# A change to a kernel

A Trainium2 kernel in Tile. Each change is traced through the code before it is run; then its result is given, and at the end why.

## The inputs

From the reference program:

~~~python
D_MODEL = 2048
BATCH = 1
SEQ = 1024
DEPTH = 1
DEC_BATCH = 1
DEC_SEQ = 512
PAST_LEN = 128
N_META = 16
MIX_WIDTH = D_MODEL
F_GROUPS = 4
F_GROUP_DIM = 128
F_WIDTH = F_GROUPS * F_GROUP_DIM
MLA_HEADS = 8
Q_LORA = 768
KV_LORA = 512
QK_NOPE = 128
QK_ROPE = 64
V_HEAD = 128
MLA_WIDTH = MLA_HEADS * V_HEAD
ROPE_THETA = 10000.0
DIFF_HEADS = 4
DIFF_QK = 64
DIFF_V = 2 * DIFF_QK
DIFF_WIDTH = DIFF_HEADS * DIFF_V
REL_BUCKETS = 32
REL_MAX_DIST = 128
Q_BLOCK = 128
NORM_EPS = 1e-6
IN_SIZES = [F_WIDTH, Q_LORA, KV_LORA, QK_ROPE,
            DIFF_HEADS * 2 * DIFF_QK, DIFF_HEADS * 2 * DIFF_QK, DIFF_WIDTH, MIX_WIDTH]
IN_WIDTH = sum(IN_SIZES)
IN_SPLITS = [int(v) for v in np.cumsum(IN_SIZES[:-1])]
kernel_name = 'hybrid_fnet_mla_diffattn_encoder'
_drawn_inputs = setup_inputs
def setup_inputs(seed: int = 0) -> dict:
    key = jax.random.key(seed)
    ks = jax.random.split(key, 20)
    nrm = jax.random.normal
    f32 = jnp.float32
    return {
        'x_prompt': nrm(ks[0], (BATCH, SEQ, D_MODEL), f32),
        'x_sample': nrm(ks[1], (DEC_BATCH, DEC_SEQ, D_MODEL), f32),
        'meta_tokens': nrm(ks[2], (N_META, D_MODEL), f32),
        'rel_bias': 0.1 * nrm(ks[3], (REL_BUCKETS, DIFF_HEADS), f32),
        'final_norm': 1.0 + 0.01 * nrm(ks[4], (D_MODEL,), f32),
        'norm_w': 1.0 + 0.01 * nrm(ks[5], (DEPTH, D_MODEL), f32),
        'w_in': nrm(ks[6], (DEPTH, D_MODEL, IN_WIDTH), f32) * D_MODEL ** -0.5,
        'w_fmix': nrm(ks[7], (DEPTH, F_GROUPS, F_GROUP_DIM, F_GROUP_DIM), f32) * F_GROUP_DIM ** -0.5,
        'q_norm': 1.0 + 0.01 * nrm(ks[8], (DEPTH, Q_LORA), f32),
        'w_uq': nrm(ks[9], (DEPTH, Q_LORA, MLA_HEADS * (QK_NOPE + QK_ROPE)), f32) * Q_LORA ** -0.5,
        'kv_norm': 1.0 + 0.01 * nrm(ks[10], (DEPTH, KV_LORA), f32),
        'w_ukv': nrm(ks[11], (DEPTH, KV_LORA, MLA_HEADS * (QK_NOPE + V_HEAD)), f32) * KV_LORA ** -0.5,
        'lam_q1': 0.1 * nrm(ks[12], (DEPTH, DIFF_QK), f32),
        'lam_k1': 0.1 * nrm(ks[13], (DEPTH, DIFF_QK), f32),
        'lam_q2': 0.1 * nrm(ks[14], (DEPTH, DIFF_QK), f32),
        'lam_k2': 0.1 * nrm(ks[15], (DEPTH, DIFF_QK), f32),
        'diff_norm': 1.0 + 0.01 * nrm(ks[16], (DEPTH, DIFF_V), f32),
        'w_o': nrm(ks[17], (DEPTH, MIX_WIDTH, D_MODEL), f32) * MIX_WIDTH ** -0.5,
    }
def setup_inputs(seed=0):
    import zlib
    import numpy as np
    out = dict(_drawn_inputs(seed))
    spreads = {}
    factors = {'rel_bias': 12.562,
     'final_norm': 187.014,
     'norm_w': 8.0,
     'q_norm': 28.314,
     'kv_norm': 30.299,
     'lam_q1': 3.529,
     'lam_q2': 200.0,
     'diff_norm': 200.0}
    for name, (base, spread) in spreads.items():
        noise = np.random.default_rng([zlib.crc32(name.encode()), seed]).standard_normal(out[name].shape)
        drawn = base * np.exp(spread * noise) if base else spread * noise
        out[name] = __import__('jax').numpy.asarray(drawn.astype(out[name].dtype))
    for name, factor in factors.items():
        out[name] = (out[name] * factor).astype(out[name].dtype)
    return out
~~~

## The kernel

This version passes the check below. Parts that the changes do not touch are left out, as marked.

~~~python
import math
import numpy as np
import concourse.bass as bass
from concourse import mybir
from concourse.masks import make_identity
F32 = mybir.dt.float32
F32R = mybir.dt.float32r
AF = mybir.ActivationFunctionType
ALU = mybir.AluOpType
AX = mybir.AxisListType
PSUM = bass.MemoryType.PSUM
DRAM = bass.MemoryType.DRAM
P = 128
D = 2048
NM = 16
KD = D // P
MLA_H = 8
DIFF_H = 4
MLA_SCALE = 1.0 / math.sqrt(192.0)
# ... lines 20 to 22 left out
KINDS = [("cq", 6, False), ("ckv", 4, True), ("kr", 1, True), ("uf", 4, True),
         ("kd", 4, True), ("vd", 4, True), ("qd", 4, False), ("gate", 16, False)]
BLOCK0 = {}
_n = 0
for _name, _c, _m in KINDS:
    BLOCK0[_name] = _n
# ... lines 29 to 41 stand in the diff
        if self.meta:
            return ap[:, 0:self.s]
# ... lines 44 to 52 stand in the diff
        self.nc = tc.nc
        self.ins = ins
        self.outs = outs
        self.scr = [{}, {}]
        self.uid = 0
    def nm(self, s):
        self.uid += 1
        return f"{s}_{self.uid}"
    def t(self, pool, shape, tag, dt=F32, bufs=None):
        kw = {} if bufs is None else {"bufs": bufs}
        return pool.tile(shape, dt, tag=tag, name=self.nm(tag), **kw)
    def split(self, hi, lo, src, scale=None):
        nc = self.nc
        if scale is None:
            nc.scalar.copy(hi, src)
            nc.vector.tensor_tensor(lo, src, hi.bitcast(F32), ALU.subtract)
        else:
            nc.scalar.activation(hi, src, AF.Copy, scale=scale)
            nc.vector.scalar_tensor_tensor(lo, src, scale, hi.bitcast(F32), ALU.mult, ALU.subtract)
    def rms_bcast(self, sp, pp, acc, n, denom, eps, rb, tag="T"):
# ... lines 73 to 75 left out
        ps = self.t(pp, [P, 512], tag, bufs=2)
        for c in range(m):
            nc.tensor.matmul(ps[0:ch, c:c + 1], acc[:, c * ch:(c + 1) * ch], self.ones, start=True, stop=True)
        v = self.t(sp, [P, 16], "rc")
        nc.vector.tensor_scalar(v[0:ch, 0:m], ps[0:ch, 0:m], 1.0 / denom, eps, ALU.mult, ALU.add)
        r = self.t(sp, [P, 16], "rc")
        nc.gpsimd.tensor_tensor(r[0:ch, 0:m], v[0:ch, 0:m], self.mhalf[0:ch, 0:m], ALU.pow)
        for c0 in range(0, m, 4):
            k = min(4, m - c0)
            pb = self.t(pp, [P, 512], tag, bufs=2)
            for c in range(k):
                nc.tensor.transpose(pb[:, c * ch:(c + 1) * ch],
                                    r[0:ch, c0 + c:c0 + c + 1].broadcast_to([ch, P]), self.ident[0:ch, 0:ch])
            nc.scalar.copy(rb[:, c0 * ch:(c0 + k) * ch], pb[:, 0:k * ch])
    def consts(self, cp):
        nc = self.nc
        self.ident = self.t(cp, [P, P], "ident")
# ... lines 93 to 98 stand in the diff
        nc.sync.dma_start(self.vecs, self.ins["vecs"])
        self.g_in = self.vecs[:, 0:16]
        self.g_q = self.vecs[:, 16:22]
        self.g_kv = self.vecs[:, 22:26]
        self.g_out = self.vecs[:, 27:43]
        self.g_d = self.t(cp, [P, 1], "g_d")
        nc.vector.tensor_scalar(self.g_d, self.vecs[:, 26:27], 1.0 - LAM_INIT, 0.5, ALU.mult, ALU.mult)
        lv = self.t(cp, [P, 4, 64], "lv")
        nc.sync.dma_start(lv, self.ins["lamv"].rearrange("a b -> (a b)").unsqueeze(0).broadcast_to([P, 256]).rearrange("p (a b) -> p a b", a=4))
        lp = self.t(cp, [P, 2, 64], "lp")
        nc.vector.tensor_tensor(lp, lv[:, 0:2, :], lv[:, 2:4, :], ALU.mult)
        ls = self.t(cp, [P, 2], "ls")
        nc.vector.tensor_reduce(ls, lp, AX.X, ALU.add)
        le = self.t(cp, [P, 2], "le")
        nc.scalar.activation(le, ls, AF.Exp)
        ld = self.t(cp, [P, 1], "ld")
        nc.vector.tensor_tensor(ld, le[:, 0:1], le[:, 1:2], ALU.subtract)
        self.nlam = self.t(cp, [P, 1], "nlam")
        nc.vector.tensor_scalar(self.nlam, ld, LAM_INIT, -1.0, ALU.add, ALU.mult)
    def scratch(self, dp):
        for g in (G1, G2):
            s = self.scr[g.i]
            nk = 1040 if g.meta else 512
            for name, c, m in KINDS:
                for b in range(c):
                    s[name, b] = self.t(dp, [P, nk if m else g.nq], f"{name}{b}_{g.i}")
            for h in range(MLA_H):
                s["qn", h] = self.t(dp, [P, g.nq], f"qn{h}_{g.i}")
                s["kn", h] = self.t(dp, [P, nk], f"kn{h}_{g.i}")
                s["vm", h] = self.t(dp, [P, nk], f"vm{h}_{g.i}")
            for h in range(MLA_H // 2):
                s["qr", h] = self.t(dp, [P, g.nq], f"qr{h}_{g.i}")
# ... lines 131 to 150 stand in the diff
            return [(ps, 0, 512)], ps
        ps = self.t(pp, [P, 3, 512], "A")
        if n == 1040:
            lst = [(ps[:, 0, 0:348], 0, 348), (ps[:, 1, 0:346], 348, 346), (ps[:, 2, 0:346], 694, 346)]
        else:
            lst = [(ps[:, j, 0:512], 512 * j, 512) for j in range(2)]
        return lst, ps
    def evac(self, dst, lst, rb, off):
        nc = self.nc
        for ps, c, n in lst:
            nc.vector.tensor_tensor(dst[:, c:c + n], ps, rb[:, off + c:off + c + n], ALU.mult)
    def inproj(self, g, xp, wp, sp, pp):
        nc = self.nc
        s = self.scr[g.i]
        one = not g.meta
        n = 1040 if g.meta else 512
        t0 = 0 if g.meta else 1040
        xh = [self.t(xp, [P, n], f"xh{k}", F32R, 1) for k in range(KD)]
# ... lines 169 to 193 stand in the diff
                    if b == 0:
                        sacc = self.t(sp, [P, n], "ssq", bufs=1)
                        nc.scalar.activation(sacc[:, 0:nn], st[:, 0:nn], AF.Square)
                    else:
                        sq = self.t(sp, [P, n], "tmp")
                        nc.scalar.activation(sq[:, 0:nn], st[:, 0:nn], AF.Square)
                        nc.gpsimd.tensor_tensor(sacc[:, 0:nn], sacc[:, 0:nn], sq[:, 0:nn], ALU.add)
                    nc.sync.dma_start(s[name, b], st[:, 0:nn])
                elif name == "gate":
                    th = self.t(sp, [P, n], "tmp")
                    nc.scalar.activation(th[:, 0:nn], st[:, 0:nn], AF.Tanh, scale=0.5)
                    nc.vector.scalar_tensor_tensor(th[:, 0:nn], th[:, 0:nn], 1.0, st[:, 0:nn], ALU.add, ALU.mult)
                    nc.sync.dma_start(s[name, b], th[:, 0:nn])
                elif name == "kr":
                    rt = self.rope_tab(sp, nn, NM if one else 0)
                    ro = self.rope(sp, st, nn, n, rt)
                    nc.sync.dma_start(s[name, b], ro[:, 0:nn])
                else:
                    nc.sync.dma_start(s[name, b], st[:, 0:nn])
            if sacc is not None:
                r2 = self.t(sp, [P, n], "rb2", bufs=1)
                self.rms_bcast(sp, pp, sacc, nn, cnt * 128.0, 1e-6, r2, "A" if one else "T")
                s["r", name] = self.t(self.dp, [P, nn], f"r{name}_{g.i}")
                nc.sync.dma_start(s["r", name], r2[:, 0:nn])
    def rope_tab(self, sp, n, pos0):
        tabs = []
        for j in range(2):
            tb = self.t(sp, [P, n], f"rope{j}", bufs=1)
            self.nc.sync.dma_start(tb, self.ins["rope"][:, j, pos0:pos0 + n])
            tabs.append(tb)
        return tabs
    def rope(self, sp, a, nn, n, tabs):
        nc = self.nc
        sw = self.t(sp, [P, n], "tmp")
        for i, j in enumerate((32, 0, 96, 64)):
            nc.scalar.copy(sw[32 * i:32 * i + 32, 0:nn], a[j:j + 32, 0:nn])
        nc.vector.tensor_tensor(sw[:, 0:nn], sw[:, 0:nn], tabs[1], ALU.mult)
        ro = self.t(sp, [P, n], "tmp")
# ... lines 232 to 272 stand in the diff
        for gi, c, c0, n in parts:
            src = self.scr[gi][name, b]
            if rows is None:
                nc.sync.dma_start(dst[:, c:c + n], src[:, c0:c0 + n])
            else:
                for j in range(2):
                    nc.sync.dma_start(dst[64 * j:64 * j + 64, c:c + n], src[rows:rows + 64, c0:c0 + n])
    def fourier(self, g, sp, pp):
# ... lines 281 to 283 left out
        S = g.s
        R = g.fr * g.fch
        norm = 0.5 / math.sqrt(S * 128.0)
        ft = self.ins[f"fft{g.i}"]
        tabs = []
        for j in range(2):
            tb = self.t(sp, [g.fr, g.fch, 2, h], f"ft{j}", F32R, 1)
            nc.gpsimd.dma_start(tb, ft[j])
            tabs.append(tb)
        cs = self.t(sp, [P, 2, P], "cs", bufs=1)
        nc.sync.dma_start(cs, self.ins["dft"])
        for gi in range(4):
            u = self.t(sp, [P, S], "fu")
            self.load_keys(u, g, "uf", gi)
            wm = self.t(sp, [P, P], "fw")
            nc.sync.dma_start(wm, self.ins["wfmix"][gi])
            ab_ps = self.t(pp, [P, 512], "T", bufs=2)
            for j in range(2):
# ... lines 302 to 316 stand in the diff
                nc.vector.tensor_tensor(x[:, 1:h], u[:, 1:h], u[:, S - 1:h:-1], op)
                if R > h + 1:
                    nc.vector.memset(x[:, h + 1:R], 0.0)
                if j == 0:
# ... lines 321 to 328 stand in the diff
                    for c in range(k):
                        nc.tensor.matmul(ps[0:g.fr, c * P:(c + 1) * P], x[:, (c0 + c) * g.fr:(c0 + c + 1) * g.fr],
# ... lines 331 to 346 stand in the diff
            nc.vector.tensor_tensor(yt, yt, gt, ALU.mult)
            nc.sync.dma_start(s["y", gi], yt)
    def values(self, g, ap, pp, name, b):
        nc = self.nc
        raw = self.t(ap, [P, g.s], "raw")
        self.load_keys(raw, g, name, b)
        v96 = self.t(ap, [P, 3, 32], "v96")
        nc.vector.tensor_copy(v96, raw[:, 0:32].unsqueeze(1).broadcast_to([P, 3, 32]))
        vh = self.t(ap, [g.kc, g.nkc, P], "vh", F32R)
        vl = self.t(ap, [g.kc, g.nkc, P], "vl", F32R)
        vt = self.t(ap, [96, P], "vt", F32R)
        for c0 in range(0, g.nkc, 4):
            ps = self.t(pp, [P, 4, P], "T", bufs=2)
            for c in range(4):
                a = 32 + (c0 + c) * g.kc
                nc.tensor.transpose(ps[0:g.kc, c, :], raw[:, a:a + g.kc], self.ident)
            self.split(vh[:, c0:c0 + 4, :], vl[:, c0:c0 + 4, :], ps[0:g.kc])
        ps = self.t(pp, [P, 4, P], "T", bufs=2)
        nc.tensor.transpose(ps[0:96, 0, :], v96.rearrange("p a b -> p (a b)"), self.ident)
        nc.scalar.copy(vt, ps[0:96, 0, :])
        nc.vector.tensor_tensor(vt[32:64], ps[32:64, 0, :], vt[32:64].bitcast(F32), ALU.subtract)
        return vh, vl, vt
    def pv(self, g, ap, pp, pns, v, out):
# ... lines 370 to 389 stand in the diff
        for c in range(g.nkc):
            nc.tensor.matmul(out, vh[:, c, :], ph[:, c, :], start=(c == 0), stop=False)
            nc.tensor.matmul(out, vh[:, c, :], pl[:, c, :], start=False, stop=False)
            nc.tensor.matmul(out, vl[:, c, :], ph[:, c, :], start=False, stop=False)
        nc.tensor.matmul(out, vt, pt, start=False, stop=True)
    def mla(self, g, ap, pp):
# ... lines 396 to 402 stand in the diff
        nc.scalar.copy(kr, raw)
        nc.vector.tensor_tensor(kr[64:128], raw[64:128], kr[64:128].bitcast(F32), ALU.subtract)
        for h in range(MLA_H):
            raw = self.t(ap, [P, S], "raw")
            self.load_keys(raw, g, "kn", h)
            kh = self.t(ap, [P, S], "kh", F32R)
            kl = self.t(ap, [P, S], "kl", F32R)
            self.split(kh, kl, raw)
            v = self.values(g, ap, pp, "vm", h)
            for q0 in range(0, g.nq, 256):
                qraw = self.t(ap, [P, 2, 256], "qraw", bufs=1)
                nc.sync.dma_start(qraw[:, 0, :], s["qn", h][:, q0:q0 + 256])
                r0 = 64 * (h % 2)
                for j in range(2):
                    nc.sync.dma_start(qraw[64 * j:64 * j + 64, 1, :], s["qr", h // 2][r0:r0 + 64, q0:q0 + 256])
                qh = self.t(ap, [P, 2, 256], "qh", F32R)
                ql = self.t(ap, [P, 2, 256], "ql", F32R)
                self.split(qh, ql, qraw)
                gt = self.t(ap, [P, 256], "gt")
                nc.sync.dma_start(gt, s["gate", 4 + h][:, q0:q0 + 256])
# ... lines 423 to 448 stand in the diff
                nc.vector.tensor_tensor(yt, o[:, 0:256], gt, ALU.mult)
                nc.sync.dma_start(s["y", 4 + h][:, q0:q0 + 256], yt)
    def bias_vectors(self, sp, pp):
        nc = self.nc
        rb = self.t(sp, [32, DIFF_H], "relb", bufs=1)
        nc.sync.dma_start(rb, self.ins["relb"])
        for c in range(4):
            oh = self.t(sp, [32, 516], "oh")
            nc.sync.dma_start(oh, self.ins["onehot"][:, c * 516:(c + 1) * 516])
            st = self.t(sp, [DIFF_H, 516], "bv")
            for c2 in range(2):
                ps = self.t(pp, [P, 512], "T", bufs=2)
                nc.tensor.matmul(ps[0:DIFF_H, 0:258], rb, oh[:, c2 * 258:(c2 + 1) * 258], start=True, stop=True)
                nc.scalar.copy(st[:, c2 * 258:(c2 + 1) * 258], ps[0:DIFF_H, 0:258])
            nc.sync.dma_start(self.bvec[:, c * 516:(c + 1) * 516], st)
    def diff(self, g, ap, pp):
# ... lines 465 to 471 stand in the diff
            base = self.bvec[h:h + 1, 0:1]
            src = bass.AP(base.tensor, base.offset - g.nq - 15 - DELTA0, [[1, P], [1, width]])
            nc.sync.dma_start(bt, src)
            ks = []
            for sub in range(2):
                raw = self.t(ap, [P, S], "raw")
                self.load_keys(raw, g, "kd", h, 64 * sub)
                k2 = self.t(ap, [P, S], f"kd{sub}", F32R, 1)
                nc.scalar.copy(k2, raw)
                nc.vector.tensor_tensor(k2[64:128], raw[64:128], k2[64:128].bitcast(F32), ALU.subtract)
                ks.append(k2)
            v = self.values(g, ap, pp, "vd", h)
            for q0 in range(0, g.nq, 256):
                qraw = self.t(ap, [P, 2, 256], "qraw", bufs=1)
# ... lines 486 to 491 left out
                self.split(qh, ql, qraw[:, :, ::-1])
                gt = self.t(ap, [P, 256], "gt")
                nc.sync.dma_start(gt, s["gate", 12 + h][:, q0:q0 + 256])
                pns = []
                for j in range(2):
                    sl = slice(j * P, (j + 1) * P)
                    b0 = g.nq - 256 - q0 + j * P
# ... lines 499 to 510 stand in the diff
                        nc.scalar.activation(pe, pe, AF.Exp, bias=st[:, 2 + sub:3 + sub], scale=0.125,
                                             accum_out=st[:, 4 + sub:5 + sub])
                        pes.append(pe)
# ... lines 514 to 527 stand in the diff
                nc.scalar.activation(sq, o[:, 0:256], AF.Square)
                og = self.t(ap, [P, 256], "og")
                nc.vector.scalar_tensor_tensor(og, o[:, 0:256], self.g_d, gt[:, ::-1], ALU.mult, ALU.mult)
                rb = self.t(ap, [P, 256], "rbd", bufs=1)
                self.rms_bcast(ap, pp, sq, 256, 128.0, 1e-5, rb)
                yt = self.t(ap, [P, 256], "yt")
                nc.vector.tensor_tensor(yt[:, ::-1], og, rb, ALU.mult)
                nc.sync.dma_start(s["y", 12 + h][:, q0:q0 + 256], yt)
    def outproj(self, units, yp, wp, sp, pp):
        nc = self.nc
        for g, c0 in units:
            s = self.scr[g.i]
            x0 = NM + c0 if g.meta else 1040
# ... lines 541 to 550 stand in the diff
                nc.sync.dma_start(r, self.ins["xt"][d * P:(d + 1) * P, x0:x0 + 512])
                ps = self.t(pp, [P, 512], "A")
                self.project(wp, [(ps, 0, 512)], yh, yl, 0, self.ins["wo"][d], 16, 4)
                nc.vector.tensor_tensor(r, r, ps, ALU.add)
# ... lines 555 to 565 stand in the diff
                nc.sync.dma_start(self.outs[g.i][d * P:(d + 1) * P, c0:c0 + 512], res[d])
    def run(self):
        tc = self.tc
        def pool(name, bufs=2, **kw):
            if "space" not in kw:
                kw["reuse_waits"] = "tile"
            return tc.tile_pool(name=name, bufs=bufs, **kw)
        with pool("dram", 1, space=DRAM) as dp, pool("const", 1) as cp:
# ... lines 574 to 605 stand in the diff
    r = ((b + 0x7FF + ((b >> 12) & 1)) & 0xFFFFF000).astype(np.uint32)
    hi = r.view(np.float32)
    return hi, (a - hi).astype(np.float32)
def _constants():
    c = {}
# ... lines 611 to 613 left out
    c["rope"] = np.stack([np.concatenate([cos] * 4), np.concatenate([-sin, sin, -sin, sin])], 1)
# ... lines 615 to 617 left out
    for g in (G1, G2):
        s = np.arange(g.fr * g.fch)
        t = np.arange(1, g.half + 1)
        th = 2.0 * np.pi * ((s[:, None] * t[None, :]) % g.s) / g.s
        tabs = []
        for f in (np.cos, np.sin):
            tab = f(th)
            tab[g.half + 1:] = 0.0
            hl = np.stack(_hilo(tab), 1)
# ... lines 627 to 638 left out
def _layout(i):
    a = {}
    meta, xp, xs = (np.asarray(i[k]) for k in ("meta_tokens", "x_prompt", "x_sample"))
# ... lines 642 to 644 left out
    for name, c, _ in KINDS:
# ... lines 646 to 651 left out
    rope = [192 * h + 128 + j for h in range(8) for j in range(64)]
    a["wuq"] = _blocks(np.asarray(i["w_uq"])[0], nope + rope, 6)
    a["wukv"] = _blocks(np.asarray(i["w_ukv"])[0], list(range(2048)), 4)
    a["wo"] = _blocks(np.asarray(i["w_o"])[0], list(range(2048)), 16)
    a["wfmix"] = np.ascontiguousarray(np.asarray(i["w_fmix"])[0])
    vec = [np.asarray(i[k])[0].reshape(-1, 128) for k in ("norm_w", "q_norm", "kv_norm", "diff_norm")]
    vec.append(np.asarray(i["final_norm"]).reshape(-1, 128))
# ... lines 659 to 662 left out
    return a
def build(shapes):
    import concourse.bacc as _bacc
    import concourse.tile as _tile
    nc = _bacc.Bacc("TRN2", target_bir_lowering=False, num_devices=1)
# ... lines 668 to 674 stand in the diff
    from concourse.bass_utils import run_bass_kernel_spmd as _run
    arrays = _layout(inputs)
    nc = build({k: v.shape for k, v in arrays.items()})
    r = _run(nc, [{f"in_{k}_dram": v for k, v in arrays.items()}], core_ids=[0])
    return tuple(np.ascontiguousarray(r.results[0][f"out_{n}_dram"].T)[None] for n in range(2))
~~~

## The check

Each version is built for the chip and then run in the instruction-level simulator with its race detector on. The run must end, and the outputs must be finite and agree with the reference within bounds. A version can fail by a data race, a semaphore race, a deadlock, NaN or inf, wrong values, a read of memory that it has not written, or a refusal by the build. The simulator fills memory that was never written with NaN and refuses most reads of bytes that still belong to an earlier tile. Tile gives a tile its slot at its first write; tiles of one tag take their slots in the order in which the code first writes them, while other ready work may be reordered; a deadlock over slots is found when the kernel is built.

## Change 1, to the kernel above

~~~diff
--- before.py
+++ after.py
@@ -29,13 +29,13 @@
     _n += _c
 NBLK = _n
 class Group:
-    def __init__(self, i, s, nq, meta, chunk, nchunk, sc, sw, fr, fch, fw):
+    def __init__(self, i, s, nq, meta, chunk, nchunk, sc, fr, fch, fw):
         self.i = i
         self.s = s
         self.nq = nq
         self.meta = meta
         self.kc, self.nkc = chunk, nchunk
-        self.sc, self.sw = sc, sw
+        self.sc = sc
         self.fr, self.fch, self.fw = fr, fch, fw
         self.half = s // 2
     def view(self, ap, dense=False):
@@ -44,9 +44,9 @@
         n = self.sc[0][2]
         if dense:
             return ap.rearrange("p (a b) -> p a b", a=2)
-        return ap.rearrange("p (a b) -> p a b", a=2)[:, :, 0:n]
-G1 = Group(0, 1040, 1024, True, 126, 8, [(1024, 1024, 16), (0, 0, 512), (512, 512, 512)], 1536, 105, 5, 260)
-G2 = Group(1, 528, 512, False, 124, 4, [(0, 0, 264), (512, 264, 264)], 1024, 89, 3, 264)
+        return ap[:, 0:1024].rearrange("p (a b) -> p a b", a=2)[:, :, 0:n]
+G1 = Group(0, 1040, 1024, True, 126, 8, [(1024, 1024, 16), (0, 0, 512), (512, 512, 512)], 105, 5, 260)
+G2 = Group(1, 528, 512, False, 124, 4, [(0, 0, 264), (512, 264, 264)], 89, 3, 264)
 class K:
     def __init__(self, tc, ins, outs):
         self.tc = tc
@@ -93,6 +93,8 @@
         make_identity(nc, self.ident)
         self.ones = self.t(cp, [P, 1], "ones")
         nc.vector.memset(self.ones, 1.0)
+        self.zero = self.t(cp, [P, 1], "zero")
+        nc.vector.memset(self.zero, 0.0)
         self.mhalf = self.t(cp, [P, 16], "mhalf")
         nc.vector.memset(self.mhalf, -0.5)
         self.vecs = self.t(cp, [P, 43], "vecs")
@@ -131,20 +133,24 @@
             for b in range(16):
                 s["y", b] = self.t(dp, [P, g.nq], f"y{b}_{g.i}")
         self.bvec = self.t(dp, [DIFF_H, NDELTA], "bvec")
+    def load_w(self, wp, wsrc, k0, n):
+        wr = self.t(wp, [P, 4, P], "wr")
+        wh = self.t(wp, [P, 4, P], "wh", F32R)
+        wl = self.t(wp, [P, 4, P], "wl", F32R)
+        self.nc.sync.dma_start(wr[:, 0:n, :], wsrc[:, k0:k0 + n, :])
+        self.split(wh[:, 0:n, :], wl[:, 0:n, :], wr[:, 0:n, :])
+        return wh, wl
+    def piece(self, w, accs, xh, xl, off, k0, n, nk):
+        wh, wl = w
+        for kk in range(n):
+            k = k0 + kk
+            for ip, (w, x) in enumerate(((wh, xh), (wh, xl), (wl, xh))):
+                for ps, c, m in accs:
+                    self.nc.tensor.matmul(ps, w[:, kk, :], x[k][:, off + c:off + c + m],
+                                          start=(k == 0 and ip == 0), stop=(k == nk - 1 and ip == 2))
     def project(self, wp, accs, xh, xl, off, wsrc, nk, step):
-        nc = self.nc
         for k0 in range(0, nk, step):
-            wr = self.t(wp, [P, 4, P], "wr")
-            wh = self.t(wp, [P, 4, P], "wh", F32R)
-            wl = self.t(wp, [P, 4, P], "wl", F32R)
-            nc.sync.dma_start(wr[:, 0:step, :], wsrc[:, k0:k0 + step, :])
-            self.split(wh[:, 0:step, :], wl[:, 0:step, :], wr[:, 0:step, :])
-            for kk in range(step):
-                k = k0 + kk
-                for ip, (w, x) in enumerate(((wh, xh), (wh, xl), (wl, xh))):
-                    for ps, c, n in accs:
-                        nc.tensor.matmul(ps, w[:, kk, :], x[k][:, off + c:off + c + n],
-                                         start=(k == 0 and ip == 0), stop=(k == nk - 1 and ip == 2))
+            self.piece(self.load_w(wp, wsrc, k0, step), accs, xh, xl, off, k0, step, nk)
     def accs(self, pp, n, one):
         if one:
             ps = self.t(pp, [P, 512], "A")
@@ -169,25 +175,34 @@
         xl = [self.t(xp, [P, n], f"xl{k}", F32R, 1) for k in range(KD)]
         acc = self.t(sp, [P, n], "ssq", bufs=1)
         rb = self.t(sp, [P, n], "rb", bufs=1)
-        for k in range(KD):
-            xr = self.t(sp, [P, n], "stage")
-            nc.sync.dma_start(xr, self.ins["xt"][k * P:(k + 1) * P, t0:t0 + n])
-            self.split(xh[k], xl[k], xr, self.g_in[:, k:k + 1])
-            if k == 0:
-                nc.scalar.activation(acc, xr, AF.Square)
-            else:
-                sq = self.t(sp, [P, n], "tmp")
-                nc.scalar.activation(sq, xr, AF.Square)
-                eng = nc.vector if k % 2 else nc.gpsimd
-                eng.tensor_tensor(acc, acc, sq, ALU.add)
+        early = 2
+        firsts = [self.accs(pp, g.nq, one)[0] for _ in range(early)]
+        for k0 in range(0, KD, 4):
+            ws = [self.load_w(wp, self.ins["win"][b], k0, 4) for b in range(early)] if k0 == 0 else None
+            for k in range(k0, k0 + 4):
+                xr = self.t(sp, [P, n], "stage")
+                nc.sync.dma_start(xr, self.ins["xt"][k * P:(k + 1) * P, t0:t0 + n])
+                self.split(xh[k], xl[k], xr, self.g_in[:, k:k + 1])
+                if k == 0:
+                    nc.scalar.activation(acc, xr, AF.Square)
+                else:
+                    sq = self.t(sp, [P, n], "tmp")
+                    nc.scalar.activation(sq, xr, AF.Square)
+                    nc.gpsimd.tensor_tensor(acc, acc, sq, ALU.add)
+            for b in range(early):
+                w = ws[b] if ws else self.load_w(wp, self.ins["win"][b], k0, 4)
+                self.piece(w, firsts[b], xh, xl, NM if g.meta else 0, k0, 4, KD)
         self.rms_bcast(sp, pp, acc, n, float(D), 1e-6, rb, "A" if one else "T")
         for name, cnt, m in KINDS:
             nn = n if m else g.nq
             off = NM if (g.meta and not m) else 0
             sacc = None
             for b in range(cnt):
-                lst, _ = self.accs(pp, nn, one)
-                self.project(wp, lst, xh, xl, off, self.ins["win"][BLOCK0[name] + b], KD, 4)
+                if name == "cq" and b < early:
+                    lst = firsts[b]
+                else:
+                    lst, _ = self.accs(pp, nn, one)
+                    self.project(wp, lst, xh, xl, off, self.ins["win"][BLOCK0[name] + b], KD, 4)
                 st = self.t(sp, [P, n], "stage")
                 self.evac(st, lst, rb, off)
                 if name in ("cq", "ckv"):
@@ -232,41 +247,41 @@
         nc.vector.tensor_tensor(ro[:, 0:nn], a[:, 0:nn], tabs[0], ALU.mult)
         nc.vector.tensor_tensor(ro[:, 0:nn], ro[:, 0:nn], sw[:, 0:nn], ALU.add)
         return ro
-    def upproj(self, g, xp, wp, sp, pp):
+    def upproj(self, g, name, xp, wp, sp, pp):
         nc = self.nc
         s = self.scr[g.i]
-        one = not g.meta
-        for name, kk, nn, gam in (("cq", 6, g.nq, self.g_q), ("ckv", 4, 1040 if g.meta else 512, self.g_kv)):
-            hs, ls = [], []
-            for k in range(kk):
-                raw = self.t(sp, [P, nn], "stage")
-                nc.sync.dma_start(raw, s[name, k])
-                hi = self.t(xp, [P, nn], f"{name}h{k}", F32R, 1)
-                lo = self.t(xp, [P, nn], f"{name}l{k}", F32R, 1)
-                self.split(hi, lo, raw, gam[:, k:k + 1])
-                hs.append(hi)
-                ls.append(lo)
-            rb = self.t(sp, [P, nn], f"r{name}", bufs=1)
-            nc.sync.dma_start(rb, s["r", name])
-            if name == "cq":
-                tabs = self.rope_tab(sp, nn, NM)
-                for b in range(12):
-                    lst, _ = self.accs(pp, nn, one)
-                    self.project(wp, lst, hs, ls, 0, self.ins["wuq"][b], 6, 3)
-                    st = self.t(sp, [P, nn], "stage")
-                    self.evac(st, lst, rb, 0)
-                    if b < 8:
-                        nc.sync.dma_start(s["qn", b], st)
-                    else:
-                        ro = self.rope(sp, st, nn, nn, tabs)
-                        nc.sync.dma_start(s["qr", b - 8], ro)
+        isq = name == "cq"
+        kk, nn, gam = (6, g.nq, self.g_q) if isq else (4, 1040 if g.meta else 512, self.g_kv)
+        step = 3 if isq else 4
+        hs, ls = [], []
+        for k in range(kk):
+            raw = self.t(sp, [P, nn], "stage")
+            nc.sync.dma_start(raw, s[name, k])
+            hi = self.t(xp, [P, nn], f"uh{k}", F32R, 1)
+            lo = self.t(xp, [P, nn], f"ul{k}", F32R, 1)
+            self.split(hi, lo, raw, gam[:, k:k + 1])
+            hs.append(hi)
+            ls.append(lo)
+        rb = self.t(sp, [P, nn], "rb", bufs=1)
+        nc.sync.dma_start(rb, s["r", name])
+        if isq:
+            tabs = self.rope_tab(sp, nn, NM)
+        cuts = [(0, 348), (348, 346), (694, 346)] if nn == 1040 else [(c, 512) for c in range(0, nn, 512)]
+        for b in range(12 if isq else 16):
+            src = self.ins["wuq" if isq else "wukv"][b]
+            ws = [self.load_w(wp, src, k0, step) for k0 in range(0, kk, step)]
+            st = self.t(sp, [P, nn], "stage")
+            for c, m in cuts:
+                ps = self.t(pp, [P, 512], "A")
+                for i, w in enumerate(ws):
+                    self.piece(w, [(ps[:, 0:m], c, m)], hs, ls, 0, i * step, step, kk)
+                nc.vector.tensor_tensor(st[:, c:c + m], ps[:, 0:m], rb[:, c:c + m], ALU.mult)
+            if not isq:
+                nc.sync.dma_start(s["vm" if b % 2 else "kn", b // 2], st)
+            elif b < 8:
+                nc.sync.dma_start(s["qn", b], st)
             else:
-                for b in range(16):
-                    lst, _ = self.accs(pp, nn, one)
-                    self.project(wp, lst, hs, ls, 0, self.ins["wukv"][b], 4, 4)
-                    st = self.t(sp, [P, nn], "stage")
-                    self.evac(st, lst, rb, 0)
-                    nc.sync.dma_start(s["vm" if b % 2 else "kn", b // 2], st)
+                nc.sync.dma_start(s["qr", b - 8], self.rope(sp, st, nn, nn, tabs))
     def load_keys(self, dst, g, name, b, rows=None):
         nc = self.nc
         parts = [(0, 0, 0, 1040)] if g.meta else [(0, 0, 0, 16), (1, 16, 0, 512)]
@@ -302,15 +317,9 @@
                 nc.tensor.matmul(ab_ps[:, j * P:(j + 1) * P], cs[:, j, :], wm, start=True, stop=True)
             ab = self.t(sp, [P, 2, P], "fab")
             nc.scalar.activation(ab, ab_ps[:, 0:256].rearrange("p (a b) -> p a b", a=2), AF.Copy, scale=norm)
-            gt = self.t(sp, [P, g.nq], "fg")
+            gt = self.t(sp, [P, g.nq], "fg", bufs=1)
             nc.sync.dma_start(gt, s["gate", gi])
-            ys = []
-            if g.meta:
-                yps = [self.t(pp, [P, 3, 512], "A") for _ in range(2)]
-                outs = [[y[:, 0, 0:260], y[:, 1, 0:260]] for y in yps]
-            else:
-                yp = self.t(pp, [P, g.sw], "S")
-                outs = [[yp[:, 512 * j:512 * j + 264]] for j in range(2)]
+            zs = []
             for j in range(2):
                 x = self.t(sp, [P, R], "fx")
                 op = ALU.add if j == 0 else ALU.subtract
@@ -321,8 +330,8 @@
                     nc.vector.tensor_copy(x[:, 0:h + 1:h], u[:, 0:h + 1:h])
                 else:
                     nc.vector.memset(x[:, 0:h + 1:h], 0.0)
-                zh = self.t(sp, [g.fr, g.fch, P], "fzh", F32R)
-                zl = self.t(sp, [g.fr, g.fch, P], "fzl", F32R)
+                zh = self.t(sp, [g.fr, g.fch, P], f"fzh{j}", F32R)
+                zl = self.t(sp, [g.fr, g.fch, P], f"fzl{j}", F32R)
                 for c0 in range(0, g.fch, 4):
                     k = min(4, g.fch - c0)
                     ps = self.t(pp, [P, 512], "T", bufs=2)
@@ -331,16 +340,18 @@
                                          ab[:, j, :], start=True, stop=True)
                     self.split(zh[:, c0:c0 + k, :], zl[:, c0:c0 + k, :],
                                ps[0:g.fr, 0:k * P].rearrange("p (a b) -> p a b", a=k))
-                for c in range(g.fch):
-                    for ip, (z, hl) in enumerate(((zh, 0), (zh, 1), (zl, 0))):
-                        for q, o in enumerate(outs[j]):
-                            nc.tensor.matmul(o, z[:, c, :], tabs[j][:, c, hl, q * g.fw:(q + 1) * g.fw],
+                zs.append((zh, zl))
+            ys = [self.t(sp, [P, h], f"fy{j}") for j in range(2)]
+            for q in range(0, h, g.fw):
+                yp = self.t(pp, [P, 1536], "S")
+                for j, (zh, zl) in enumerate(zs):
+                    o = yp[:, 512 * j:512 * j + g.fw]
+                    for c in range(g.fch):
+                        for ip, (z, hl) in enumerate(((zh, 0), (zh, 1), (zl, 0))):
+                            nc.tensor.matmul(o, z[:, c, :], tabs[j][:, c, hl, q:q + g.fw],
                                              start=(c == 0 and ip == 0), stop=(c == g.fch - 1 and ip == 2))
-                y = self.t(sp, [P, h], f"fy{j}")
-                for q, o in enumerate(outs[j]):
-                    nc.scalar.copy(y[:, q * g.fw:(q + 1) * g.fw], o)
-                ys.append(y)
-            yt = self.t(sp, [P, g.nq], "fyt")
+                    nc.scalar.copy(ys[j][:, q:q + g.fw], o)
+            yt = self.t(sp, [P, g.nq], "fyt", bufs=1)
             n1 = h - NM + 1
             nc.vector.tensor_tensor(yt[:, 0:n1], ys[0][:, NM - 1:h], ys[1][:, NM - 1:h], ALU.subtract)
             nc.vector.tensor_tensor(yt[:, g.nq - 1:n1 - 1:-1], ys[0][:, 0:h - 1], ys[1][:, 0:h - 1], ALU.add)
@@ -370,20 +381,19 @@
         nc = self.nc
         vh, vl, vt = v
         ph = self.t(ap, [g.kc, g.nkc, 256], "ph", F32R)
-        pl = self.t(ap, [g.kc, g.nkc, 256], "pl", F32R)
+        pl = self.t(ap, [g.kc, g.nkc, 256], "pl", F32R, 1)
         pt = self.t(ap, [96, 256], "pt", F32R)
         for j in range(2):
             for c0 in range(0, g.nkc, 4):
                 ps = self.t(pp, [P, 4, P], "T", bufs=2)
                 for c in range(4):
-                    a = (c0 + c) * g.kc
-                    nc.tensor.transpose(ps[0:g.kc, c, :], pns[j][:, a:a + g.kc], self.ident)
+                    a = 32 + (c0 + c) * g.kc
+                    nc.tensor.transpose(ps[0:g.kc, c, :], pns[j][0][:, a:a + g.kc], self.ident)
                 sl = slice(j * P, (j + 1) * P)
                 self.split(ph[:, c0:c0 + 4, sl], pl[:, c0:c0 + 4, sl], ps[0:g.kc])
         ps = self.t(pp, [P, 4, P], "T", bufs=2)
-        a = g.kc * g.nkc
         for j in range(2):
-            nc.tensor.transpose(ps[0:96, j, :], pns[j][:, a:a + 96], self.ident)
+            nc.tensor.transpose(ps[0:96, j, :], pns[j][1].rearrange("p a b -> p (a b)"), self.ident)
         pv2 = pt.rearrange("p (a b) -> p a b", a=2)
         nc.scalar.copy(pv2, ps[0:96, 0:2, :])
         nc.vector.tensor_tensor(pv2[64:96], ps[64:96, 0:2, :], pv2[64:96].bitcast(F32), ALU.subtract)
@@ -396,7 +406,6 @@
         nc = self.nc
         s = self.scr[g.i]
         S = g.s
-        n32 = g.kc * g.nkc
         raw = self.t(ap, [P, S], "raw")
         self.load_keys(raw, g, "kr", 0)
         kr = self.t(ap, [P, S], "kr", F32R, 1)
@@ -423,26 +432,25 @@
                 pns = []
                 for j in range(2):
                     sl = slice(j * P, (j + 1) * P)
-                    ps = self.t(pp, [P, g.sw], "S")
+                    ps = self.t(pp, [P, 1536], "S")
                     passes = [(qh[:, 0, sl], kh), (qh[:, 0, sl], kl), (ql[:, 0, sl], kh),
                               (qh[:, 1, sl], kr), (ql[:, 1, sl], kr)]
                     for ip, (q, k) in enumerate(passes):
                         for c, k0, n in g.sc:
                             nc.tensor.matmul(ps[:, c:c + n], q, k[:, k0:k0 + n], start=(ip == 0), stop=(ip == 4))
-                    sv = g.view(ps)
                     st = self.t(ap, [P, 4], "st")
-                    nc.vector.tensor_reduce(st[:, 0:1], sv, AX.X if g.meta else AX.XY, ALU.max)
+                    pe = self.t(ap, [P, S], "pe", bufs=4)
+                    nc.vector.tensor_tensor_reduce(g.view(pe, True), g.view(ps),
+                                                   g.view(self.zero.broadcast_to([P, S]), True),
+                                                   1.0, -3.0e38, ALU.add, ALU.max, accum_out=st[:, 0:1])
                     nc.gpsimd.tensor_scalar(st[:, 1:2], st[:, 0:1], -MLA_SCALE, 0.0, ALU.mult, ALU.add)
-                    pe = self.t(ap, [P, S], "pe")
-                    nc.scalar.activation(g.view(pe, True), sv, AF.Exp,
-                                         bias=st[:, 1:2], scale=MLA_SCALE, accum_out=st[:, 2:3])
+                    nc.scalar.activation(pe, pe, AF.Exp, bias=st[:, 1:2], scale=MLA_SCALE, accum_out=st[:, 2:3])
                     nc.vector.reciprocal(st[:, 3:4], st[:, 2:3])
-                    pn = self.t(ap, [P, n32 + 96], "pn")
-                    nc.gpsimd.tensor_scalar(pn[:, 0:n32], pe[:, 32:S], st[:, 3:4], 0.5, ALU.mult, ALU.mult)
-                    nc.gpsimd.tensor_scalar(pn[:, n32:].rearrange("p (a b) -> p a b", a=3),
-                                            pe[:, 0:32].unsqueeze(1).broadcast_to([P, 3, 32]),
+                    p96 = self.t(ap, [P, 3, 32], "p96", bufs=4)
+                    nc.gpsimd.tensor_scalar(p96, pe[:, 0:32].unsqueeze(1).broadcast_to([P, 3, 32]),
                                             st[:, 3:4], 0.5, ALU.mult, ALU.mult)
-                    pns.append(pn)
+                    nc.gpsimd.tensor_scalar(pe[:, 32:S], pe[:, 32:S], st[:, 3:4], 0.5, ALU.mult, ALU.mult)
+                    pns.append((pe, p96))
                 o = self.t(pp, [P, 512], "V")
                 self.pv(g, ap, pp, pns, v, o[:, 0:256])
                 yt = self.t(ap, [P, 256], "yt")
@@ -465,7 +473,6 @@
         nc = self.nc
         s = self.scr[g.i]
         S = g.s
-        n32 = g.kc * g.nkc
         width = S + g.nq - P
         for h in range(DIFF_H):
             bt = self.t(ap, [P, width], "bt", bufs=1)
@@ -499,12 +506,12 @@
                     st = self.t(ap, [P, 9], "sd")
                     pes = []
                     for sub in range(2):
-                        ps = self.t(pp, [P, g.sw], "S")
+                        ps = self.t(pp, [P, 1536], "S")
                         for ip, q in enumerate((qh, ql)):
                             for c, k0, n in g.sc:
                                 nc.tensor.matmul(ps[:, c:c + n], q[:, sub, sl], ks[sub][:, k0:k0 + n],
                                                  start=(ip == 0), stop=(ip == 1))
-                        pe = self.t(ap, [P, S], "pe")
+                        pe = self.t(ap, [P, S], "pe", bufs=4)
                         nc.vector.tensor_tensor_reduce(g.view(pe, True), g.view(ps), g.view(bt[:, b0:b0 + S], True),
                                                        1.0, -3.0e38, ALU.add, ALU.max, accum_out=st[:, sub:sub + 1])
                         nc.gpsimd.tensor_scalar(st[:, 2 + sub:3 + sub], st[:, sub:sub + 1], -0.125, 0.0, ALU.mult, ALU.add)
@@ -514,14 +521,13 @@
                     nc.vector.reciprocal(st[:, 6:8], st[:, 4:6])
                     nc.vector.tensor_tensor(st[:, 8:9], st[:, 7:8], self.nlam, ALU.mult)
                     nc.gpsimd.tensor_scalar(pes[0], pes[0], st[:, 6:7], 1.0, ALU.mult, ALU.mult)
-                    pn = self.t(ap, [P, n32 + 96], "pn")
-                    nc.vector.scalar_tensor_tensor(pn[:, 0:n32], pes[1][:, 32:S], st[:, 8:9], pes[0][:, 32:S],
-                                                   ALU.mult, ALU.add)
-                    nc.vector.scalar_tensor_tensor(pn[:, n32:].rearrange("p (a b) -> p a b", a=3),
-                                                   pes[1][:, 0:32].unsqueeze(1).broadcast_to([P, 3, 32]), st[:, 8:9],
+                    p96 = self.t(ap, [P, 3, 32], "p96", bufs=4)
+                    nc.vector.scalar_tensor_tensor(p96, pes[1][:, 0:32].unsqueeze(1).broadcast_to([P, 3, 32]), st[:, 8:9],
                                                    pes[0][:, 0:32].unsqueeze(1).broadcast_to([P, 3, 32]),
                                                    ALU.mult, ALU.add)
-                    pns.append(pn)
+                    nc.vector.scalar_tensor_tensor(pes[1][:, 32:S], pes[1][:, 32:S], st[:, 8:9], pes[0][:, 32:S],
+                                                   ALU.mult, ALU.add)
+                    pns.append((pes[1], p96))
                 o = self.t(pp, [P, 512], "V")
                 self.pv(g, ap, pp, pns, v, o[:, 0:256])
                 sq = self.t(ap, [P, 256], "sq", bufs=1)
@@ -541,10 +547,10 @@
             yh = [self.t(yp, [P, 512], f"yh{e}", F32R, 1) for e in range(16)]
             yl = [self.t(yp, [P, 512], f"yl{e}", F32R, 1) for e in range(16)]
             for e in range(16):
-                raw = self.t(sp, [P, 512], "oraw")
+                raw = self.t(sp, [P, 512], "stage")
                 nc.sync.dma_start(raw, s["y", e][:, c0:c0 + 512])
                 self.split(yh[e], yl[e], raw)
-            ssq = self.t(sp, [P, 512], "ossq", bufs=1)
+            ssq = self.t(sp, [P, 512], "ssq", bufs=1)
             res = []
             for d in range(16):
                 r = self.t(yp, [P, 512], f"res{d}", bufs=1)
@@ -555,11 +561,11 @@
                 if d == 0:
                     nc.scalar.activation(ssq, r, AF.Square)
                 else:
-                    sq = self.t(sp, [P, 512], "osq")
+                    sq = self.t(sp, [P, 512], "tmp")
                     nc.scalar.activation(sq, r, AF.Square)
                     nc.vector.tensor_tensor(ssq, ssq, sq, ALU.add)
                 res.append(r)
-            rb = self.t(sp, [P, 512], "orb", bufs=1)
+            rb = self.t(sp, [P, 512], "rb", bufs=1)
             self.rms_bcast(sp, pp, ssq, 512, float(D), 1e-6, rb, "A")
             for d in range(16):
                 nc.vector.scalar_tensor_tensor(res[d], res[d], self.g_out[:, d:d + 1], rb, ALU.mult, ALU.mult)
@@ -574,32 +580,38 @@
             self.dp = dp
             self.consts(cp)
             self.scratch(dp)
-            with pool("ps1", 2, space=PSUM) as pp:
-                with pool("x1", 1) as xp, pool("w1", 3) as wp, pool("s1", 2) as sp:
-                    self.inproj(G1, xp, wp, sp, pp)
-                with pool("x1b", 1) as xp, pool("w1b", 3) as wp, pool("s1b", 2) as sp:
-                    self.upproj(G1, xp, wp, sp, pp)
-                    self.bias_vectors(sp, pp)
-                with pool("f1", 2) as fp:
-                    self.fourier(G1, fp, pp)
-            with pool("ps2s", 1, space=PSUM) as pp, pool("ps2a", 2, space=PSUM) as pa:
-                with pool("x2", 1, side="right") as xp, pool("w2", 2, side="right") as wp, pool("s2", 2, side="right") as sp:
-                    with pool("a1", 2) as ap:
-                        self.mla(G1, ap, pp)
-                    with pool("a1d", 2) as ap:
-                        self.diff(G1, ap, pp)
-                    self.inproj(G2, xp, wp, sp, pa)
-                with pool("x2b", 1, side="right") as xp, pool("w2b", 3, side="right") as wp, pool("s2b", 2, side="right") as sp:
-                    self.upproj(G2, xp, wp, sp, pa)
-            with pool("ps3s", 1, space=PSUM) as pp, pool("ps3o", 2, space=PSUM) as po:
-                with pool("y", 1, side="right") as yp, pool("wo", 2, side="right") as wp, pool("so", 2, side="right") as sp:
-                    with pool("f2", 2) as fp:
-                        self.fourier(G2, fp, pp)
-                    with pool("a2", 2) as ap:
-                        self.mla(G2, ap, pp)
-                    with pool("a2d", 2) as ap:
-                        self.diff(G2, ap, pp)
-                    self.outproj([(G1, 0), (G1, 512), (G2, 0)], yp, wp, sp, po)
+            with pool("w", 3, side="right") as wp:
+                with pool("ps1", 2, space=PSUM) as pp, pool("s1", 2, side="right") as sp:
+                    with pool("x1", 1, side="right") as xp:
+                        self.inproj(G1, xp, wp, sp, pp)
+                        self.bias_vectors(sp, pp)
+                with pool("ps2", 1, space=PSUM) as pp, pool("ps2a", 2, space=PSUM) as pa:
+                    with pool("s1b", 2, side="right") as sp:
+                        with pool("d1", 2) as ap:
+                            self.diff(G1, ap, pp)
+                        with pool("f1", 2) as fp:
+                            self.fourier(G1, fp, pp)
+                        with pool("x1q", 1, side="right") as xp:
+                            self.upproj(G1, "cq", xp, wp, sp, pa)
+                        with pool("x1k", 1, side="right") as xp:
+                            self.upproj(G1, "ckv", xp, wp, sp, pa)
+                    with pool("s2", 2, side="right") as sp:
+                        with pool("m1", 2) as ap:
+                            self.mla(G1, ap, pp)
+                        with pool("x2", 1, side="right") as xp:
+                            self.inproj(G2, xp, wp, sp, pa)
+                        with pool("d2", 2) as ap:
+                            self.diff(G2, ap, pp)
+                        with pool("f2", 2) as fp:
+                            self.fourier(G2, fp, pp)
+                        with pool("x2q", 1, side="right") as xp:
+                            self.upproj(G2, "cq", xp, wp, sp, pa)
+                        with pool("x2k", 1, side="right") as xp:
+                            self.upproj(G2, "ckv", xp, wp, sp, pa)
+                        with pool("m2", 2) as ap:
+                            self.mla(G2, ap, pp)
+                        with pool("y", 1, side="right") as yp:
+                            self.outproj([(G1, 0), (G1, 512), (G2, 0)], yp, wp, sp, pa)
 def _hilo(a):
     a = np.asarray(a, np.float32)
     b = a.view(np.uint32).astype(np.uint64)
@@ -668,7 +680,7 @@
     ins = {k: nc.dram_tensor(f"in_{k}_dram", s, F32, kind="ExternalInput").ap() for k, s in shapes.items()}
     outs = [nc.dram_tensor(f"out_{n}_dram", s, F32, kind="ExternalOutput").ap()
             for n, s in enumerate(((D, 1024), (D, 512)))]
-    with _tile.TileContext(nc) as tc:
+    with _tile.TileContext(nc, schedule_with_timeline_sim=False) as tc:
         K(tc, ins, outs).run()
     return nc
 def kernel(**inputs):
~~~

### Trace

1. The diff in order, with no judgement.
- `Group` loses `sw`; `view` now slices `ap[:, 0:1024]`.
- `consts` adds `zero`, [P,1].
- `project` is split into `load_w` and `piece`; tags "wr", "wh", "wl".
- `inproj` opens two "A" accumulators as `firsts` and runs cq blocks 0 and 1 while x is being loaded; the squares are all added on gpsimd.
- `upproj` takes a name, uses tags "uh", "ul", "rb", and one-bank "A" tiles per cut.
- `fourier` takes "S" [P,1536] per q and has "fzh0"/"fzh1", "fzl0"/"fzl1".
- `pv` reads tuples; "pl" drops to one slot.
- `mla` replaces reduce plus exp from PSUM with `tensor_tensor_reduce` into "pe" (4 slots) and adds "p96".
- `diff` writes in place in `pes[1]`.
- `outproj` renames tags to "stage", "ssq", "tmp", "rb".
- `run` rearranges the pools and phases; the TileContext gets a flag.

2. `view`. For G2 the score tile is [P,1536]; `ap[:, 0:1024]` as (2,512), cut to 264, gives columns 0..263 and 512..775, which is where `sc` of G2 writes (0 and 512, 264 each). For G1 `ap[:, 0:self.s]` is 0..1039, and `sc` writes 0..511, 512..1023, 1024..1039. All bytes read are written.

3. PSUM banks. ps1: "A" [P,3,512] is 3 banks, two slots make 6, and "T" makes 2: 8 in all. ps2 with one buffer: "S" 3, "V" 1, "T" 2, so 6; ps2a: "A" [P,512] times 2 is 2. The sum is 8, which fits exactly. `inproj(G2, ..., pa)` calls `accs` with `one` true, so it takes the one-bank form, and `rms_bcast` gets tag "A", so no "T" appears in ps2a.

4. `inproj(G1)`. `firsts = [self.accs(pp, g.nq, one)[0] ...]` with nq 1024 yields two pieces of 512 in each 3-bank tile. First trip k0=0: `ws` holds two weight sets of the three slots; then xh[0..3] are made, and `piece` for b=0 starts with `k == 0 and ip == 0`. Middle trip k0=8: weights are loaded per b, with neither start nor stop. Last, k0=12: stop at k=15, ip=2. Each 512-column piece is its own bank, so interleaving two open groups clears no foreign written-bits. The column offset is NM=16, and 16+1024=1040 fits xh.

5. Can G1 run out of "A" slots? Both are held by `firsts` until `evac(st, lst, rb, off)`. `rb` comes from `rms_bcast(..., "A" if one else "T")`, and `one` is False, so it takes "T". `rb` becomes ready, the evacuations of cq 0 and 1 run, and cq 2 gets the freed slot. G1 is closed by the "T" choice.

6. `inproj(G2)`, same question. `pp` is `pa`, pool "ps2a" with bufs 2. `accs` with `one` does `ps = self.t(pp, [P, 512], "A")`, giving two tiles, and `early = 2` makes both. Their first writes are the `piece` matmuls at k0=0, b=0 and b=1. Slots in use: 2 of 2.
After k0=12 the code calls `self.rms_bcast(sp, pp, acc, n, float(D), 1e-6, rb, "A" if one else "T")`, and here the tag is "A". Inside, `ps = self.t(pp, [P, 512], tag, bufs=2)` is a third "A" tile of the same pool, with the same two slots. Its first write is the matmul of `acc` with `self.ones`.

7. What frees a slot? The last accessor of `firsts[0]` is `evac` at name "cq", b=0: `nc.vector.tensor_tensor(dst[:, c:c + n], ps, rb[:, off + c:...], ALU.mult)`. It reads `rb`. `rb` is written only by `nc.scalar.copy(rb[:, c0 * ch:...], pb[...])` in `rms_bcast`, from `pb`, another "A" tile, whose transpose reads `r`, which derives from the blocked `ps`. `firsts[1]` is freed by the same kind of `evac` at b=1.
So the third tile waits for `evac`, `evac` waits for `rb`, and `rb` waits for the third tile: a cycle.

8. Could reordering open it? Tiles of one tag are first written in code order, so `firsts[0]` and `firsts[1]` get their slots before the norm's tile. Even if the norm's tile could come first, that order is not the one the code writes. The leftover "A" tiles of the earlier `upproj(G1, ...)` have been evacuated without needing this `rb`, so they only free slots. No third slot exists: `bufs=2` in both calls. The cycle stands on every schedule.

9. Does the build refuse something earlier? SBUF in the G1 input phase: x1 is 32 tiles of 4160 = 133120 B; w is 3x3x2048 = 18432; s1 holds ssq, rb, rb2, rope0, rope1 (20800) plus stage and tmp (16640) plus oh and bv (8256), about 45.8 KB; constants are some 3 KB. That is near 200 KB in decimal, against about 208 KiB (212992 B) that the Trainium skill's SBUF page gives as usable, so it fits by over 10 KB. In d1 the tags sum to around 106 KB, with s1b about 29 KB and w 18 KB: ample. The later phases are smaller on the right, with y at 98304 B.

10. `mla` operands. `tensor_tensor_reduce` has one PSUM input (`ps`) and one SBUF input (`zero` broadcast): the PSUM page's limit of one PSUM tensor input per VectorE instruction holds. `zero` is memset in `consts` first. The gpsimd operations touch only `pe`, `p96` and `st`, all SBUF. `p96` reads pe 0..31 and the scaling touches 32..S, which are disjoint.

11. "pe" with 4 slots in `diff`: two per j, both j alive, four in all. `pes[0]` has its last reader in the in-place combine, and `pes[1]` in `pv`'s transposes. None of these waits on a later "pe", so the next q0 proceeds.

12. Order of phases: `diff(G1)` needs kd, vd, qd, gate and bvec, which come from `inproj` and `bias_vectors`. `mla(G1)` follows both `upproj` calls. `outproj` comes last, and its "A" tile is freed before its norm, because the norm's input `ssq` rests only on residuals already added. In `fourier` q runs 0 and 260 for G1 and 0 for G2, which covers h.

13. Weighing. The arithmetic and indexing traced here hold, and space fits. The certain fault is the slot cycle in `inproj(G2)`: two accumulators occupy both "A" slots while the norm that they need for evacuation asks for a third. The build should stop there with a deadlock before any simulation.

Verdict before the run: it deadlocks (chance of passing: 3 in 100).

### Result

The version deadlocked.

~~~text
DeadlockException: Deadlock detected!
Tile rope0_3741_20668 (needed by I-20669, InstDMACopy from kernel.py::237) is waiting for a slot of tag 'rope0' of pool 's2' (bufs=1); all of that tag's slots are held by rope0_2887_16786.
Tile rope1_3742_20670 (needed by I-20671, InstDMACopy from kernel.py::237) is waiting for a slot of tag 'rope1' of pool 's2' (bufs=1); all of that tag's slots are held by rope1_2888_16788.
Tile wh_2752_16100 (needed by I-16103, InstTensorCopy from kernel.py::67) is waiting for a slot of tag 'wh' of pool 'w' (bufs=3); all of that tag's slots are held by wh_2743_16046, wh_2746_16064, wh_2749_16082.
Tile A_2733_16018 (needed by I-16019, InstMatmult from kernel.py::78) is waiting for a slot of tag 'A' of pool 'ps2a' (bufs=2); all of that tag's slots are held by A_2676_15762, A_2677_15763.
Tile wr_2763_16160 (needed by I-16163, InstDMACopy from kernel.py::140) is waiting for a slot of tag 'wr' of pool 'w' (bufs=3); all of that tag's slots are held by wr_2751_16099, wr_2757_16124, wr_2760_16142.
Tile raw_3360_19302 (needed by I-19303, InstDMACopy from kernel.py::291) is waiting for a slot of tag 'raw' of pool 'd2' (bufs=2); all of that tag's slots are held by raw_3356_19286, raw_3358_19294.
Tile bt_3429_19553 (needed by I-19554, InstDMACopy from kernel.py::481) is waiting for a slot of tag 'bt' of pool 'd2' (bufs=1); all of that tag's slots are held by bt_3355_19284.
If the tiles on a line above must be live at the same time, raise bufs= for their tag or give some of them another tag.
  line 689, in kernel: nc = build({k: v.shape for k, v in arrays.items()})
  line 683, in build: with _tile.TileContext(nc, schedule_with_timeline_sim=False) as tc:
~~~

## Trying a fix

Steps 6 and 7 name this fault. In pool `ps2a` (`bufs=2`), `A_2733` is the norm's tile for the matmul at line 78; `A_2676` and `A_2677` are `firsts`, set off by `early = 2`. G2 must leave one slot free; one early block does that without borrowing "T" from `mla`.

~~~diff
--- before.py
+++ after.py
@@ -176,5 +176,5 @@
         acc = self.t(sp, [P, n], "ssq", bufs=1)
         rb = self.t(sp, [P, n], "rb", bufs=1)
-        early = 2
+        early = 1 if one else 2
         firsts = [self.accs(pp, g.nq, one)[0] for _ in range(early)]
         for k0 in range(0, KD, 4):
~~~

With one early block, G2 holds one "A" slot. The norm's `ps` takes the other, is released after `v` is computed, and the single `pb` for 512 columns takes it next. Then `rb` is complete and block 0 can be evacuated; block 1 goes through `project`. G1 is unchanged. Space and bank totals do not grow. The remaining risk is a numerical or race fault in the rearranged phases that the deadlock hid, since nothing has been simulated yet. Chance of passing: 85 in 100.

The patched version passed the check.

The run confirms that one early block in G2 ends the deadlock and that no second fault was hidden; the patched version was not run on a chip. The patch cures the fault. It gives up the early start of cq block 1 in G2, while G1 keeps both blocks. That one `pb` serves 512 columns rests on the left-out lines that set `ch` and `m`. Giving the norm the "T" tiles of `ps2` is another place to mend, which was not tried.

## Why change 1 failed

The rule is that tiles of one tag get their slots at their first writes, in code order, so a tile whose release needs a later tile of the same tag must leave a slot for it. It comes from the check's description. Before the change the norm's tiles stood before the first accumulator of `inproj` in the code, so no "A" tile of `inproj` that waits for `rb` could hold a slot that the norm still needed. In G1 the norm's tag "T" still protects it.

On a chip. The build stops while the instructions are being ordered, so no program exists and nothing reaches a chip.

The trace in hindsight. The forecast was right. Steps 6 and 7 decided it, and both hold. One detail of step 8 is wrong: it says "`bufs=2` in both calls", but `accs` passes no `bufs` in `self.t(pp, [P, 512], "A")`. Its two slots come from the pool's default in `pool("ps2a", 2, space=PSUM)`. The count of two still holds.

Step 9's sums recount correctly for the tags it names: 133120 + 18432 + 45696 = 197248 B before constants. It leaves out the small tags "rc" and "relb", which changes nothing. The patched version passes, which settles the doubts on space and operands in steps 9 and 10. The range of `q` in step 12 takes `h` from left-out lines, and the `diff` sum in step 9 takes the sizes of `qh` and `ql` from them.

To carry over. When accumulators are opened before a norm whose result is needed to evacuate them, count the slots of the tag that the norm itself takes on each branch, here "A" for the one-bank group and "T" for the other.
